# A change to a kernel

A Trainium2 kernel in raw Bass. Each change is traced through the code before it is run; then its result is given, and at the end why.

## The inputs

From the reference program:

~~~python
D_MODEL = 1024
BATCH = 1
SEQ = 256
DEPTH = 2
MLA_HEADS = 8
QK_NOPE = 64
QK_ROPE = 32
V_HEAD = 64
Q_LORA = 256
KV_LORA = 256
ROPE_THETA = 10000.0
ATTN_BLOCK = 128
SC_GROUPS = 8
SC_WIDTH = 512
SC_K = 3
CF_GROUPS = 8
CF_WIDTH = 512
CF_K = 31
GM_GROUPS = 4
GM_WIDTH = 512
GM_CHUNK = 128
N_BRANCH = 4
FFN_HIDDEN = -(-8 * D_MODEL // (3 * 256)) * 256
N_IN = Q_LORA + KV_LORA + QK_ROPE + 3 * SC_WIDTH + 2 * CF_WIDTH + 2 * GM_WIDTH + N_BRANCH * D_MODEL
EPS = 1e-6
CHUNK = 64
N_MEM = 256
NORM_EPS = 1e-6
NEG_INF = -1e30
RWKV_HEADS = 8
RWKV_HEAD_DIM = 64
RWKV_DIM = RWKV_HEADS * RWKV_HEAD_DIM
RWKV_DECAY_RANK = 64
RWKV_A_RANK = 64
RWKV_V_RANK = 32
RWKV_GATE_RANK = 128
RWKV_LNX_EPS = 1e-5 * RWKV_HEAD_DIM
RWKV_SIZES = (RWKV_DIM, RWKV_DIM, RWKV_DIM, RWKV_DECAY_RANK, RWKV_A_RANK, RWKV_GATE_RANK)
RWKV_COLS = sum(RWKV_SIZES)
DSA_HEADS = 8
DSA_HEAD_DIM = 64
DSA_DIM = DSA_HEADS * DSA_HEAD_DIM
IDX_HEADS = 8
IDX_DIM = 64
DSA_TOPK_MAX = 256
Q_BLOCK = 128
def setup_inputs(seed=0):
    out = dict(first_inputs(seed))
    for name, value in second_inputs(seed + 1).items():
        if name != "x":
            out[name + "_2"] = value
    return out
def setup_inputs(seed=0):
    import zlib
    import numpy as np
    out = dict(_drawn_inputs(seed))
    spreads = {}
    factors = {'mla_q_norm': 7.928,
     'mla_kv_norm': 5.704,
     'cf_conv_b': 2.674,
     'cf_ln_b': 4.345,
     'gm_ln_b': 3.812,
     'gm_bs': 5.0,
     'gate_b': 4.464,
     'norm_mix_2': 5.937,
     'rwkv_w2_2': 25.582,
     'rwkv_a0_2': 8.0,
     'rwkv_v0_2': 3.642,
     'rwkv_kk_2': 64.0,
     'rwkv_ka_2': 8.0,
     'rwkv_lnx_g_2': 64.0,
     'rwkv_lnx_b_2': 64.0,
     'dsa_q_norm_2': 55.007,
     'dsa_k_norm_2': 58.519,
     'idx_k_norm_2': 50.946,
     'norm_mem_2': 34.821,
     'mem_tok_norm_2': 31.7,
     'mem_q_norm_2': 33.262,
     'mem_k_norm_2': 33.202,
     'norm_ffn_2': 37.293,
     'moe_bias_2': 58.528,
     'rwkv_w0_2': 3.644}
    for name, (base, spread) in spreads.items():
        noise = np.random.default_rng([zlib.crc32(name.encode()), seed]).standard_normal(out[name].shape)
        drawn = base * np.exp(spread * noise) if base else spread * noise
        out[name] = jnp.asarray(drawn.astype(out[name].dtype))
    for name, factor in factors.items():
        out[name] = (out[name] * factor).astype(out[name].dtype)
    return out
~~~

## The kernel

This version passes the check below. Parts that the changes do not touch are left out, as marked.

~~~python
import numpy as np
from contextlib import ExitStack
import concourse.bass as bass
from concourse import mybir
S = 256
F32 = mybir.dt.float32
F32R = mybir.dt.float32r
I32 = mybir.dt.int32
U32 = mybir.dt.uint32
ALU = mybir.AluOpType
ACT = mybir.ActivationFunctionType
AXX = mybir.AxisListType.X
# ... lines 13 to 21 left out
NVEC = 2 * (sum(n for _, _, n in VECS1) + sum(n for _, _, n in VECS2)) + 2
# ... lines 23 to 31 left out
class Step:
    def __init__(self, kind):
        self.kind = kind
class Space:
    def __init__(self, v, i, free):
        self.v, self.i, self.free, self.out = v, i, free, "held"
class Ring:
    def __init__(self, views):
        self.views, self.now, self.i = views, [None] * len(views), 0
    def take(self):
        n = len(self.views)
        i = next(j % n for j in range(self.i, self.i + n) if self.now[j % n] is None or self.now[j % n].out != "held")
# ... lines 44 to 49 left out
    def next(self, name, inc=1):
        if name not in self.sem:
            self.sem[name] = self.ctx.enter_context(self.nc.semaphore(name))
            self.count[name] = 0
        self.count[name] += inc
        return self.sem[name], self.count[name]
# ... lines 56 to 58 left out
    def wait_ge(self, *signals):
        for sem, value in flat(signals):
            if self.seen.get(sem.name, 0) < value:
                self.e.wait_ge(sem, value)
                self.seen[sem.name] = value
# ... lines 64 to 67 left out
def flat(signals):
    r = []
    for s in signals:
        if isinstance(s, list):
            r += flat(s)
        elif s is not None:
# ... lines 74 to 126 left out
def build(nc, ctx, ins, out):
    P = Signals(nc, ctx)
# ... lines 129 to 138 left out
    VEC = sb("VEC", NVEC)
# ... lines 140 to 172 left out
    h2 = [pair(t[:, :]) for t in (HH, HL)]
    def vec(key, l, i=0, n=1):
        o = VO[key, l] + i
        return VEC[:, o:o + n]
    placed = [0]
    def big(off, *shape, dt=F32):
        n = int(np.prod(shape))
        assert off + n <= ARENA, (off, shape)
        placed[0] += 1
        v = nc.alloc_sbuf_tensor_at(f"b{placed[0]}_{off}", [128, n], dt, offset=arena_at + 4 * off)[:, :]
        if len(shape) == 1:
            return v
        if len(shape) == 2:
            return v.rearrange("p (a b) -> p a b", b=shape[1])
        if len(shape) == 3:
            return v.rearrange("p (a b c) -> p a b c", b=shape[1], c=shape[2])
        return v.rearrange("p (a b c d) -> p a b c d", b=shape[1], c=shape[2], d=shape[3])
    def big2(off, *shape):
        n = int(np.prod(shape))
        return [big(off, *shape, dt=F32R), big(off + n, *shape, dt=F32R)]
    def bc(ap, n):
        return ap.unsqueeze(1).broadcast_to([ap.shape[0], n, ap.shape[-1]])
    def kcols(split):
        return lambda k: (split[0][:, k, :], split[1][:, k, :])
    def step(kind):
        st = Step(kind)
        steps.append(st)
        return st
    def bank(ring):
        b = ring.take()
        b.ps = b.v
        b.full = None
        return b
    def a_bank(full=True):
        b = bank(Ab)
        b.at = b.i + 4
        if full:
            b.full = P.next(f"ps{b.at}_full")
        return b
    def emptied(b):
        b.out = P.next(f"ps{b.at}_out")
        return b.out
    units, marks = [], [0]
    class Slots:
        def __init__(self, views):
            self.slots, self.i = [], -1
            self.more(views, None)
        def more(self, views, after):
            for v in views:
                a = Step("slot")
                a.v, a.last = v, after
                self.slots.append(a)
        def take(self):
            self.i = (self.i + 1) % len(self.slots)
            return self.i, self.slots[self.i]
    def used_by(hi, lo, free):
        a = Step("use")
        a.hi, a.lo, a.free = hi, lo, free
        return a
    raws, splits = Slots(WF), Slots(list(zip(WH, WL)))
    HAS_UNITS = {"tile_gate", "tile_value", "tile_down", "first_units", "wide", "copy_rs", "up_gate", "shift_rs", "y_out", "copy", "glu", "times", "gelu", "gate1", "gate2", "merge", "add_x", "shift", "q", "values1", "values2",
                 "values3", "keys2", "mem_key", "mem_parts"}
    def unit(arr, b0, m, k0, k1):
        return unit_of(arr[b0:b0 + m, :, k0 * 128:k1 * 128].rearrange("b p n -> p b n"), m, (k1 - k0) * 128)
    def unit_of(src, m, n, rows=None):
        u = Step("unit")
        u.i = len(units)
        u.src, u.m, u.n, u.rows, u.gains = src, m, n, rows, None
        f, raw = raws.take()
# ... lines 242 to 248 stand in the diff
        u.buf = raw.v[:, 0:w]
        u.whi, u.wlo = [x[:, 0:w] for x in split.v]
        units.append(u)
        return u
    def chunks(kt):
        c = -(-kt // 8)
        cuts = [round(kt * i / c) for i in range(c + 1)]
        return list(zip(cuts, cuts[1:]))
    def piece(u, col, t, k0, k1):
        p = Step("piece")
        p.u, p.col, p.t, p.k0, p.k1 = u, col, t, k0, k1
        p.mark = P.next("gemm")
        u.free = p.mark
        return p
    def gemm(kind, banks, kt, rhs, rdy, fields, ending=False, closing=False):
        wide = SLOT // (kt * 128) if kt <= 4 else 1
        for n, blocks in enumerate(banks):
            st = step("gemm")
            st.kind = kind
            st.bk = bank(Gb)
            st.bk.at = st.bk.i
            st.kt, st.rhs, st.rdy, st.n = kt, rhs, rdy, n
            st.pieces, held = [], None
            cuts = chunks(kt)
            st.ends_last = n == 0 and len(cuts) > 1
            parts = [(t, c) for t in range(len(blocks)) for c in cuts]
            if st.ends_last:
                parts.sort(key=lambda a: a[1] == cuts[-1])
            for t, (k0, k1) in parts:
                arr, b = blocks[t]
                b0 = b - b % wide
                key = (id(arr), b0, k0)
                if held is None or held[0] != key:
                    held = (key, unit(arr, b0, wide, k0, k1))
                st.pieces.append(piece(held[1], (b - b0) * kt * 128, t, k0, k1))
            if closing:
                st.split_to = held[1].i + 1 + min(AHEAD, len(banks) - 1 - n)
            else:
                st.split_to = held[1].i + 1 + AHEAD + (ending and n == len(banks) - 1)
            st.bk.full = st.pieces[-1].mark
            fields(n, st)
            if st.bk.out == "held" and kind != "gelu":
                emptied(st.bk)
            yield
    def pairs(arr, b0, nb):
        return [[(arr, b) for b in range(i, min(i + 2, b0 + nb))] for i in range(b0, b0 + nb, 2)]
    def split(dst, src, rdy, fac=1.0):
        st = step("split")
        st.dst, st.src, st.rdy, st.fac = dst, src, rdy, fac
        st.hi, st.lo = P.next("sp_hi"), P.next("sp_lo")
        return [st.hi, st.lo]
    def sums(src, nt, fold=True):
        o = Step("sums")
        o.src, o.nt, o.bk, o.wait, o.end = src, nt, a_bank(full=False), [], None
        o.seen, o.total, o.fold = 0, None, fold
        return o
    def sums_part(o, sq, first, last):
        st = step("sums")
        st.o, st.sq, st.first, st.last, st.us, st.rdy = o, sq, first, last, (0, 1), sq.done
        o.end = st.done = P.next("sums")
        sq.sc.out = st.done
    def sums_half(o, sq, u):
        st = step("sums")
        st.o, st.sq, st.first, st.last, st.us, st.rdy = o, sq, False, u == 1, (u,), sq.done
        o.end = st.done = sq.sc.out = P.next("sums")
    def fold_in(o, sq):
        st = step("fold")
        st.sc, st.sq, st.before = o.total.sc, sq, o.total.done
        st.done = sq.sc.out = P.next("fold")
        o.total = st
# ... lines 319 to 333 left out
        st = step("square")
        st.sc, st.src, st.t0, st.rdy = Scr.take(), o.src[:, t0:t0 + 2, :], t0, rdy
        st.done = P.next("square")
        o.wait.append(st)
        sums_pe(o, keep)
    def mean_rs(src, nt, scale, eps, rdy, final=1.0, o=None):
        if o is None:
# ... lines 341 to 347 left out
        st = mean(o, scale, eps, final)
# ... lines 349 to 351 left out
        st = step("mean")
        st.o, st.scale, st.eps, st.final, st.sc = o, scale, eps, final, Scr.take()
        emptied(o.bk)
        st.rs = P.next("rs")
        return st
    def spread(mn):
        st = step("spread")
        st.bk, st.sc, st.rdy = a_bank(), mn.sc, mn.rs
        mn.sc.out = st.bk.full
        return st.bk
    def head_rs(kind, src, nt, scale, eps, rdy, fields, heads=2, floor=None):
# ... lines 363 to 378 left out
        for t0 in range(0, nt, 2):
            st = step(kind)
# ... lines 381 to 399 left out
    def rmsnorm(src, nt, gkey, l, dst, rdy, war=None, o=None):
        bk = yield from mean_rs(src, nt, 1.0 / (128 * nt), 1e-6, rdy, o=o)
        toks = {}
        for t in range(0, nt, 2):
            st = step("scaled")
            st.src, st.t, st.gains, st.bk, st.sc, st.rdy = src, t, [vec(gkey, l, t + u) for u in range(2)], bk, Scr.take(), rdy
# ... lines 406 to 422 left out
    def x_parts(p):
# ... lines 424 to 426 left out
        st = step("x_parts")
        st.p, st.gains = p, [vec(key, l, 2 * p + u) for u in range(2)]
        st.rdy = x_ready[p] if isinstance(x_ready[p], list) else [x_ready[p]] * 2
        st.dst = [d[:, 2 * p:2 * p + 2, :] for d in xg[0]]
        st.hi, st.lo = [P.next("xp_hi") for _ in range(2)], [P.next("xp_lo") for _ in range(2)]
        for u in range(2):
            xg_rdy[2 * p + u] = [st.hi[u], st.lo[u]]
        return st
    def x_low(xp, us=(0, 1)):
        if xp is not None:
# ... lines 437 to 442 left out
    class Wide:
        def __init__(self, kind, banks, rhs, rdy, kt=8):
            self.kind, self.jobs, self.kt = kind, [], kt
# ... lines 446 to 457 left out
        def part(self, k0, k1, job=None):
            for i, (b, us, pieces) in enumerate(self.jobs):
                if job not in (None, i):
                    continue
                st = step("wide")
                st.bk, st.pieces, st.k0, st.k1, st.rhs, st.rdy, st.kt = b, pieces, k0, k1, self.rhs, self.rdy, self.kt
                st.split_to = us[-1].i + 1
                if k1 == self.kt:
                    st.split_to = self.jobs[-1][1][-1].i + 1 + min(i + 1, AHEAD)
        def take_out(self, fields, raw, ahead=None):
            then = []
            for n, (b, us, pieces) in enumerate(self.jobs):
                st = step(self.kind + "_w")
                st.bk = b
                then.append(fields(n, st))
                if raw is not None:
                    raw_fields(st, raw)
                elif st.bk.out == "held":
                    emptied(st.bk)
                if n == ahead:
                    step("first_units").split_to = self.jobs[-1][1][-1].i + 1 + 2 * AHEAD
            while then:
                then = [g for g in [f() for f in then if f is not None] if g is not None]
    def raw_fields(st, raw):
        st.rsb = raw.rsb
# ... lines 483 to 485 left out
    def start(kind, banks, fields, parts, ahead=None):
        raw = Step("raw")
        raw.key, raw.l, _ = HEADS[stage_no[0]]
        if stage_no[0] == 0:
            tables = rope_tables(ins["positions"], VEC[:, NVEC - 2:NVEC - 1], (COS, SIN))
            next(tables)
            for p in range(4):
                x_low(x_parts(p))
                if p % 2:
                    step("first_units").split_to = AHEAD * (1 + p // 2)
            for p in range(4):
                x_squares(p)
        raw.rhs, raw.rdy = kcols(xg[0]), dict(xg_rdy)
        w = Wide(kind, banks, raw.rhs, raw.rdy)
# ... lines 500 to 507 left out
        if stage_no[0] == 0:
            made = list(tables)
            rope[0] = [rope_sin(st) for st in made]
# ... lines 511 to 514 left out
        st = step("rsb")
        st.bk, st.war = bk, list(rsb_read)
        rsb_read.clear()
        raw.rsb = emptied(st.bk)
        w.take_out(fields, raw, ahead)
        next_head()
        return raw
    def last_apart(banks):
        return banks[:-1] + [[b] for b in banks[-1]]
    def gemm_late(kind, banks, rhs, rdy, fields):
        w = Wide(kind, banks[:2], rhs, rdy)
# ... lines 526 to 530 left out
        yield from gemm(kind, banks[2:], 8, rhs, rdy, lambda n, st: fields(n + 2, st), True)
    def rest_raw(kind, banks, raw, fields):
        def f(n, st):
            fields(n, st)
            raw_fields(st, raw)
        yield from gemm(kind, banks, 8, raw.rhs, raw.rdy, f)
    def normed_x(raw):
        toks, before = {}, None
# ... lines 539 to 541 left out
        for t in range(0, 8, 2):
            st = step("scaled_rsb")
            st.t, st.gains, st.rdy, st.sc = t, [vec(raw.key, raw.l, t + u) for u in range(2)], raw.rsb, Scr.take()
# ... lines 545 to 547 left out
            if before is not None:
# ... lines 549 to 553 left out
    POST, ADDED = (0, 1, 2, 4, 6), (0, 6)
    def residual_rms(m, rdy, fac, o):
        mn = mean(o, fac * fac / 1024, 1e-6, fac)
        bk = spread(mn)
        step("first_units").split_to = len(units) + 4
# ... lines 559 to 594 left out
    def y_out(Y, key, l, war, ys, yd):
        last = []
        def f(n, st):
# ... lines 598 to 606 left out
            st.dst, st.gains, st.war = Y[:, st.t:st.t + st.w, :], [vec(key, l, st.t + u) for u in range(st.w)], war
# ... lines 608 to 619 left out
        st = step("load")
        st.dst, st.src, st.rdy, st.queue = dst, src, rdy, queue
        st.done = P.next("ld_" + slot, 16)
# ... lines 623 to 627 left out
    def attention(nh, q, kk, scale, v, dst, dv, rdy, nks=(256, 256), pen=None, own=None, late_sums=False):
        kept, turned, done = {}, {}, []
        paired = dv == 64
        def scores_of(h):
            st = Step("scores" if pen is None else "scores_pen")
# ... lines 633 to 635 left out
            if pen is None:
# ... lines 637 to 654 left out
        for h in range(nh + 2):
            if h < nh:
                if pen is None:
# ... lines 658 to 708 left out
        st = step("rope_sin")
        st.o, st.ang, st.done = table.o, table.ang, P.next("rope")
        return st.done
    rope = [None, []]
    def block1_mix(l):
# ... lines 714 to 747 left out
        raw = start("copy_rs", pairs(wa, 0, 4), to_c, POST)
        hd = {}
        def products0():
            yield from rest_raw("copy_rs", pairs(wb, 12, 4), raw, to_a)
            yield from rest_raw("copy_rs", pairs(wb, 0, 4), raw, to_b)
        def normed():
            hd.update((yield from normed_x(raw)))
# ... lines 755 to 841 left out
        def queries(cq, ck):
# ... lines 843 to 871 left out
            st.split_to = u.i + 1 + AHEAD
# ... lines 873 to 876 left out
        def rest():
# ... lines 878 to 913 left out
            st.split_to = u.i + 1 + AHEAD
# ... lines 915 to 999 left out
    def first_up(Wg, Wu, nt, F2, parts):
# ... lines 1001 to 1015 left out
        raw = start("up_gate", [[(Wg, j), (Wu, j)] for j in range(2)], to_f(0), parts, 1)
        late.clear()
        for _ in rest_raw("up_gate", [[(Wg, j), (Wu, j)] for j in range(2, nt)], raw, to_f(2)):
# ... lines 1019 to 1032 left out
    def block1_ffn(l):
# ... lines 1034 to 1037 left out
        tables, made = rope_tables(ins["positions_2"], VEC[:, NVEC - 1:NVEC], (COS2, SIN2)), []
        for n, _ in enumerate(gemm("y_out", last_apart(pairs(ins["w_ffn_out"][l], 0, 8)), 22, kcols(F2), fd, y_out(Y, "nfo", l, None, ys, yd), True)):
            if l and n < 3:
                made.append(next(tables))
            if l and n in (2, 3):
                rope[1].append(rope_sin(made[n - 1]))
# ... lines 1044 to 1051 left out
    after = []
# ... lines 1053 to 1076 left out
        st = step("mem_rs")
        st.bk, st.mn = spread(mn), mn
        mn.sc.out = st.done = emptied(st.bk)
        st.tokens = P.next("mem_tokens")
        mn.sc.out = [st.done, st.tokens]
        mem_rs["done"] = [st.done, st.tokens]
    def memory_unit(c, l, after):
        u = Step("unit")
        u.i = len(units)
        u.src, u.m, u.n, u.rows = ins["memT"][:, c * SLOT:(c + 1) * SLOT].rearrange("p (m n) -> p m n", m=1), 1, SLOT, None
        f, raw = raws.take()
        u.raw_after, raw.last, u.split_after = raw.last, u, used_by(None, None, after)
        u.raw, u.hi, u.lo, u.free = P.next(f"w_raw{f}", 16), P.next("w_hi"), P.next("w_lo"), None
        u.buf = raw.v[:, 0:SLOT]
        u.whi, u.wlo = [t[:, c * SLOT:(c + 1) * SLOT] for t in (HH, HL)]
        u.gains = [vec("mtok", l, 4 * c + i) for i in range(4)]
        units.append(u)
        return u
    def block2_mix(l):
# ... lines 1096 to 1118 left out
        raw = start("shift_rs", [[(w_in, 12)], [(w_in, 13)], [(w_in, 4), (w_in, 5)]], to_first, ADDED if l else POST, 0)
# ... lines 1120 to 1144 left out
        def projections():
# ... lines 1146 to 1182 left out
            side, parts, early = decays(), normed_x(raw), early() if l else iter(())
# ... lines 1184 to 1187 left out
            for n, _ in enumerate(rest_raw("shift_rs", [[(w_in, t), (w_in, t + 1)] for t in order], raw, lambda n, st: to_p(order[n], st))):
# ... lines 1189 to 1197 left out
        def rwkv():
# ... lines 1199 to 1261 left out
            def half(kind, g, n):
                st = step(kind)
# ... lines 1264 to 1320 left out
            for kind in ("g_out", "g_state"):
                for g in halves:
                    st = step(kind)
                    st.g, st.diag, st.bks = g, diag, []
                    for c in range(2 if kind == "g_out" or g.blk == 0 else 1):
# ... lines 1326 to 1366 left out
        def sparse():
# ... lines 1368 to 1391 left out
            def da_fields(st):
                st.gains, st.gain = [vec(keys[t], l) for t in range(st.t0, st.t0 + st.m)], None
# ... lines 1394 to 1440 left out
        def beside():
# ... lines 1442 to 1444 left out
            for st in steps[steps_of["gate2_at"]:]:
                if st.kind in HAS_UNITS:
                    st.split_to = min(st.split_to, us[0].i)
            step("mem_parts").split_to = us[1].i + 1
            mh.update({k: [us[k // 4].hi, us[k // 4].lo] for k in range(8)})
# ... lines 1450 to 1494 left out
        def key_fields(st):
            st.gains, st.gain = [mg.dst] * 2, mg.done
# ... lines 1497 to 1506 left out
    def block2_mem(l):
# ... lines 1508 to 1514 left out
        before = stage_end[0]
# ... lines 1516 to 1525 left out
        def values(g):
# ... lines 1527 to 1530 left out
            st.split_to = u.i + 1 + AHEAD
# ... lines 1532 to 1644 left out
        st = step("identity")
        st.IDR, st.TRI, st.TRIR, st.ONESR = IDR, TRI, TRIR, ONESR
        st.rdy, st.done = [rdy, moe["ld"]], P.next("moe_ident")
# ... lines 1648 to 1651 left out
        st = step("logits")
        st.p, st.bk, st.RTs, st.rt, st.x = p, moe["lg"], RTs, moe["rt"], xg[0]
        st.rdy = [xg_rdy[2 * p], xg_rdy[2 * p + 1]]
# ... lines 1655 to 1663 left out
    def block2_moe():
        tiles = []
        sums_pe(x_sums[0])
        st = step("mean_moe")
        st.o, st.RSM, st.scale, st.eps = x_sums[0], RSM, 1.0 / 1024, 1e-6
        emptied(st.o.bk)
        st.rs = P.next("rs")
        rs = st.rs
        logits(3)
        st = step("route")
        st.bk, st.rs, st.RSM, st.BI, st.ld = moe["lg"], rs, RSM, BI, moe["ld"]
        st.LG, st.M8, st.IX, st.IXF, st.OH, st.MASK, st.EX, st.GT = LG, M8, IX, IXF, OH, MASK, EX, GT
        emptied(st.bk)
        st.d, st.ex, st.mask = P.next("rt_d"), P.next("rt_exp"), P.next("route")
        rt = st
        st = step("gates")
        st.r, st.rs, st.RSM, st.EX, st.OH, st.GT = rt, rs, RSM, EX, OH, GT
        st = step("ranks")
        st.bk, st.MASK, st.TRIR, st.ONESR, st.RK, st.rdy = a_bank(), MASK, TRIR, ONESR, RK, [rt.mask, moe["idr"]]
        rk = emptied(st.bk)
        xt_turns(1)
        st = step("ranking")
        st.RK, st.REV, st.KEY, st.K8, st.PICK, st.TMP, st.EJ, st.EK, st.ROWS, st.IDF, st.IDI, st.rdy = RK, REV, KEY, K8, PICK, TMP, EJ, EK, ROWS, IDF, IDI, rk
        st.MASK, st.RKM, st.RKS = MASK, RKM, RKS
        st.rows, st.done = P.next("moe_rows"), P.next("moe_ranks")
        rows, ranks = st.rows, st.done
        raws.more([big(20736 + SLOT * i, SLOT) for i in range(6)], used_by(rows, None, None))
        splits.more([[big(26880 + 2 * SLOT * i + SLOT * z, SLOT, dt=F32R) for z in range(2)] for i in range(2)], used_by(None, None, rows))
# ... lines 1692 to 1728 left out
        def gather(i):
# ... lines 1730 to 1735 left out
            for k in range(0, 8, nk):
                if i == 0 and k >= 4:
                    step("first_units").split_to = len(units) + k // 2 - 1
                for z in range(2):
# ... lines 1740 to 1742 left out
                    if t.parted is not None:
# ... lines 1744 to 1749 left out
        def expert_unit(t, at):
            name, u, n = ("moe_up_a", at, 1024) if at < 16 else ("moe_up_b", at - 16, 768) if at < 24 else ("moe_down", at - 24, 1024)
            return unit_of(ins[name].rearrange("e u p n -> (e u p) n"), 1, n, (IDI[:, t.s, at:at + 1], rows))
# ... lines 1753 to 1756 left out
        def up_half(t, c, h):
# ... lines 1758 to 1763 left out
            st.split_to = u.i + 1 + AHEAD_TILE
# ... lines 1765 to 1768 left out
            if h == 0:
                st.sc, st.th = [Scr.take() for _ in st.bks], [P.next("tile_th") for _ in st.bks]
                t.gate_step = st
                if t.parted is not None:
                    st.sums, st.side, st.sum = Scr.take(), P.next("tile_side"), st.bks[t.parted].out
                    st.held = P.next("tile_held")
            else:
# ... lines 1776 to 1780 left out
                if t.parted is not None:
                    st.side, st.sum, st.made = P.next("tile_side"), st.bks[t.parted].out, P.next("tile_made")
                    t.gate_step.sums.out = t.gate_step.sc[t.parted].out = st.made
                t.f_done = [b.out for b in st.bks]
                if t.parted is not None:
                    t.f_done[t.parted] = st.made
        def turn_up(t, c):
            n = W[c] // 128
            t.turned[c] = []
            for m in range(t.n):
# ... lines 1791 to 1795 left out
                st.hi = P.next("tile_hi")
                lo = emptied(st.bk)
                t.turned[c].append(st.bk.full)
                for k in range(4 * c, 4 * c + n):
                    t.ft.setdefault(k, []).append([st.hi, lo])
        def down_part(t, at, bks, half, us, order, ending):
# ... lines 1802 to 1806 left out
            st.split_to = at[us[-1]].i + 1 + AHEAD_TILE
            if ending:
# ... lines 1809 to 1811 left out
                st.hi, t.dd[half] = [], []
                for b in bks:
                    b.full = st.pieces[-1].mark
                    st.hi.append(P.next("tile_d"))
                    t.dd[half].append([st.hi[-1], emptied(b)])
# ... lines 1817 to 1869 left out
        st = step("place_gates")
        st.TMP, st.PICK, st.RSM, st.GM, st.GT, st.done = TMP, PICK, RSM, GM, GT, P.next("moe_gates")
# ... lines 1872 to 1882 left out
        for i, s in enumerate(IN_TURN):
# ... lines 1884 to 1897 left out
            if p and p.s in WOVEN_WITH:
                down_expert(t, lambda: next_gathered(i))
                yield
                continue
# ... lines 1902 to 1921 left out
    def pe_program(e):
        E = Engine(e, own["pe"])
# ... lines 1924 to 1931 left out
        def gemm_step(st):
# ... lines 1933 to 1936 left out
            for p in st.pieces:
                E.wait_ge(p.u.hi)
                E.wait_ge(p.u.lo)
                for k in range(p.k0, p.k1):
# ... lines 1941 to 1944 left out
                    if st.ends_last:
                        first, end = first and p is st.pieces[0], end and p is st.pieces[-1]
                    r = product(st.bk.ps[:, p.t * S:(p.t + 1) * S], (p.u.whi[:, c], p.u.wlo[:, c]), st.rhs(k), first, end)
                r.then_inc(p.mark[0])
        def wide(st):
            E.wait_ge(st.bk.free)
            for p in st.pieces:
                E.wait_ge(p.u.hi)
                E.wait_ge(p.u.lo)
                for k in range(st.k0, st.k1):
                    E.wait_ge(st.rdy[k])
                    c = slice(p.col + k * 128, p.col + (k + 1) * 128)
                    r = product(st.bk.ps[:, p.t * S:(p.t + 1) * S], (p.u.whi[:, c], p.u.wlo[:, c]), st.rhs(k), k + p.t == 0, k + 1 == st.kt and p is st.pieces[-1])
# ... lines 1958 to 2002 left out
        def values1(st):
            E.wait_ge(st.rdy)
            for g, (pa, pb) in enumerate(st.pieces):
                u = pa.u
                E.wait_ge(u.hi)
                E.wait_ge(u.lo)
                for tb, p in enumerate((pa, pb)):
                    E.wait_ge(st.bks[tb].free)
                    o = st.bks[tb].ps[:, g * S:(g + 1) * S].rearrange("p (h n) -> p h n", h=4)
                    for k in range(2):
                        w = [x.rearrange("p (h k n) -> p h k n", h=4, k=2)[:, :, k, 64:128] for x in (u.whi, u.wlo)]
                        r = product(o, [x[:, tb * 128:(tb + 1) * 128] for x in st.rhs(k)], w, k == 0, k == 1)
                    r.then_inc(p.mark[0])
        def rows_of_weights(st):
            E.wait_ge(st.rdy)
            for k0, (pa, pb) in zip(st.k0s, st.pieces):
                u = pa.u
                E.wait_ge(u.hi)
                E.wait_ge(u.lo)
                for tb, p in enumerate((pa, pb)):
                    E.wait_ge(st.bks[tb].free)
                    for k in (k0, k0 + 1):
                        c = slice((k - k0) * 512, (k - k0 + 1) * 512)
                        r = product(st.bks[tb].ps[:, :], [x[:, tb * 128:(tb + 1) * 128] for x in st.rhs(k)], (u.whi[:, c], u.wlo[:, c]),
# ... lines 2027 to 2283 left out
                mm(st.bk.ps[:, b * 128:(b + 1) * 128], t.SEL[:, b, c], st.IDR)
            for b in range(2):
                r = mm(st.bk.ps[:, S:S + 2], t.SEL[:, b, c].bitcast(F32), st.GM[:, t.s, b, :], b == 0, b == 1)
            r.then_inc(st.bk.full[0])
        def gather(st):
            t = st.t
            w = 128 * t.places
            E.wait_ge(t.sel, st.xt)
            E.wait_ge(st.bk.free)
            for i in range(st.nk):
                k = st.k + i
                for b in range(2):
                    r = mm(st.bk.ps[:, i * w:(i + 1) * w], st.XT[st.z][:, b, k * 128:(k + 1) * 128], t.SEL[:, b, 0:w], b == 0, b == 1)
            r.then_inc(st.bk.full[0])
        def tile_up(st):
            for b in st.bks:
                E.wait_ge(b.free)
            for p in st.pieces:
                E.wait_ge(st.t.xg[2 * (p.k0 // st.t.nk):2 * (p.k0 // st.t.nk) + 2])
                E.wait_ge(p.u.hi)
                E.wait_ge(p.u.lo)
                for k in range(p.k0, p.k1):
                    c = slice((k - p.k0) * st.w, (k - p.k0 + 1) * st.w)
                    for m, b in enumerate(st.bks):
                        x0 = st.t.col + m * 128
                        if m == st.t.parted:
                            for w in (p.u.whi, p.u.wlo):
                                r = mm(b.ps[:, 0:st.w], st.XG[0][:, k, x0:x0 + 128], w[:, c], k == 0 and w is p.u.whi, k == 7 and w is p.u.wlo)
                            continue
                        r = product(b.ps[:, 0:st.w], [x[:, k, x0:x0 + 128] for x in st.XG], (p.u.whi[:, c], p.u.wlo[:, c]), k == 0, k == 7)
                r.then_inc(p.mark[0])
        def tile_turn(st):
            E.wait_ge(st.rdy)
            E.wait_ge(st.bk.free)
            w = 64 if st.parted else 128
            for i in range(st.n):
                r = turn(st.bk.ps[:, i * 128:i * 128 + w], st.F[0:w, i * 128:(i + 1) * 128])
            r.then_inc(st.bk.full[0])
        def tile_down(st):
            for b in st.bks:
                E.wait_ge(b.free)
            for p in st.pieces:
                E.wait_ge(p.u.hi)
                E.wait_ge(p.u.lo)
                for k, at in p.k0:
                    for m, b in enumerate(st.bks):
                        E.wait_ge(st.t.ft[k][m])
                        if m == st.t.parted:
                            for w in (p.u.whi, p.u.wlo):
                                r = mm(b.ps[:, :], st.FT[m][0][:, k, :], w[:, at:at + 512], k == st.first and w is p.u.whi, k == st.end and w is p.u.wlo)
                            continue
                        r = product(b.ps[:, :], [x[:, k, :] for x in st.FT[m]], [x[:, at:at + 512] for x in (p.u.whi, p.u.wlo)], k == st.first, k == st.end)
                r.then_inc(p.mark[0])
        def scatter(st):
            t, n = st.t, st.n
            E.wait_ge(t.dd[n // 2], t.sides)
            E.wait_ge(st.bk.free)
            for u in range(2):
                f = slice((2 * n + u) * 128, (2 * n + u + 1) * 128)
                for m in range(t.n):
                    for z in range(2):
                        r = mm(st.bk.ps[:, u * S:(u + 1) * S], st.DD[m][z][:, f], t.SELT[m], m + z == 0, m + z == t.n)
            r.then_inc(st.bk.full[0])
        table = dict(xt_turn=xt_turn, ranks=ranks, pick=pick, gather=gather, tile_gate=tile_up, tile_value=tile_up, tile_turn=tile_turn,
                     tile_down=tile_down, scatter=scatter, wide=wide, copy_rs=gemm_step, up_gate=gemm_step, shift_rs=gemm_step, y_out=gemm_step, sums=sums_step, spread=spread, hsums=hsums, kk_norm=hspread, y_norm=hspread, gain_norm=hspread, kr_rope=kr_rope, q=gemm_step, q_turn=q_turn,
                     values1=values1, values2=rows_of_weights, values3=rows_of_weights, conv_mean=conv_mean, scores=scores, scores_rs=scores, scores_two=scores_two, att_turn=att_turn,
                     att_out=att_out, att_outs=att_outs, gm_mix=gm_mix, decay=decay, v_low=v_low, v_mix=v_mix, rw_bonus=rw_bonus, g_turn=g_turn, g_product=g_product, g_low=g_low, g_w=g_w,
                     g_double=g_double, g_merge_z=g_merge_z, g_merge=g_merge, g_solve=g_solve, g_out=g_out, g_state=g_state, state=state, y_state=y_state, y_center=y_center,
                     keys2=gemm_step, keys2_turn=keys2_turn, rope2=rope2, index=index, logits=logits, copy=gemm_step, mem_key=gemm_step, glu=gemm_step, times=gemm_step,
                     gelu=gemm_step, gate1=gemm_step, gate2=gemm_step, merge=gemm_step, add_x=gemm_step, shift=gemm_step)
# ... lines 2354 to 2364 stand in the diff
                if u.gains is None:
                    e.activation(u.whi, u.buf, ACT.Copy).then_inc(u.hi[0])
                    continue
                E.wait_ge(t_vec)
                for i, g in enumerate(u.gains):
                    ins = e.activation(u.whi[:, i * S:(i + 1) * S], u.buf[:, i * S:(i + 1) * S], ACT.Copy, scale=g)
                ins.then_inc(u.hi[0])
            made[0] = max(made[0], min(upto, len(units)))
        def load(st):
            if st.queue == "act":
                E.wait_ge(st.rdy)
                e.dma_start(st.dst, st.src).then_inc(st.done[0], 16)
        def split_step(st):
            E.wait_ge(st.rdy)
            e.activation(st.dst[0], st.src, ACT.Copy, scale=st.fac).then_inc(st.hi[0])
        def square(st):
            E.wait_ge(st.rdy)
            E.wait_ge(st.sc.free)
            e.activation(pair(st.sc.v), st.src, ACT.Square).then_inc(st.done[0])
        def x_parts(st):
            E.wait_ge(t_vec)
            for u in range(2):
                E.wait_ge(st.rdy[u])
                e.activation(st.dst[0][:, u, :], x3[:, 2 * st.p + u, :], ACT.Copy, scale=st.gains[u]).then_inc(st.hi[u][0])
        def v_first(st):
            E.wait_ge(st.rdy)
            e.activation(st.dst, st.src, ACT.Copy).then_inc(st.done[0])
        def rsb(st):
            E.wait_ge(st.war)
            E.wait_ge(st.bk.full)
            e.activation(RSB[:, :], st.bk.ps[:, 0:S], ACT.Copy).then_inc(st.bk.out[0])
        def y_out(st):
            E.wait_ge(st.war, t_vec)
            E.wait_ge(st.sq.sc.free)
            E.wait_ge(st.bk.full)
            w = st.w * S
            e.activation(st.sq.sc.v[:, st.at:st.at + w], st.bk.ps[:, 0:w], ACT.Square).then_inc(st.sq.done[0])
            for u in range(st.w):
                ins = e.activation(st.dst[:, u, :], st.bk.ps[:, u * S:(u + 1) * S], ACT.Copy, scale=st.gains[u])
            ins.then_inc(st.bk.out[0])
        def up_gate(st):
            s = st.sc.v
            E.wait_ge(st.gp)
            e.activation(s[:, S:2 * S], s[:, 0:S], ACT.Tanh, scale=0.5).then_inc(st.th[0])
        def hsums(st):
            E.wait_ge(st.rdy)
            E.wait_ge(st.sc.free)
            e.activation(pair(st.sc.v[:, 0:st.m * S]), st.src, ACT.Square).then_inc(st.sq[0])
        def copy(st):
            E.wait_ge(st.war)
            E.wait_ge(st.bk.full)
            e.activation(st.dst, st.src, ACT.Copy).then_inc(st.bk.out[0])
        def glu(st):
            E.wait_ge(st.sc.free)
            E.wait_ge(st.bk.full)
            e.activation(st.sc.v, st.bk.ps[:, :], ACT.Tanh, scale=0.5).then_inc(st.bk.out[0])
        def q(st):
            E.wait_ge(st.bk.full)
            e.activation(st.QT[0:96, 2 * st.p:2 * st.p + 2, :], pair(st.bk.ps[0:96, :]), ACT.Copy).then_inc(st.bk.out[0])
        def values1(st):
            for tb, b in enumerate(st.bks):
                E.wait_ge(b.full)
                e.activation(st.V[:, tb, :], b.ps[:, :], ACT.Copy).then_inc(b.out[0])
        def values3_out(st):
            E.wait_ge(st.war, st.m)
            for tb, b in enumerate(st.bks):
                E.wait_ge(b.full)
                e.activation(st.V[:, tb, :], b.ps[:, :], ACT.Copy, scale=st.rs[:, tb:tb + 1]).then_inc(b.out[0])
        def mem_rs_row(st):
# ... lines 2434 to 2606 left out
        def gather(st):
            if st.t.parted is not None:
# ... lines 2609 to 2621 left out
        def tile_gate(st):
            E.wait_ge(st.t.sides)
            for m, b in enumerate(st.bks):
                E.wait_ge(st.sc[m].free)
                E.wait_ge(b.full)
                if m == st.t.parted:
# ... lines 2628 to 2632 left out
                    continue
                e.activation(st.sc[m].v[:, 0:st.w], b.ps[:, 0:st.w], ACT.Tanh, scale=st.t.GC[m][:, 0:1]).then_inc(st.th[m][0])
        def tile_value(st):
            if st.t.parted is not None:
# ... lines 2637 to 2640 left out
        def tile_turn(st):
            E.wait_ge(st.war)
            E.wait_ge(st.bk.full)
            if st.parted:
                v = st.bk.ps[:, 0:128 * st.n].rearrange("p (k n) -> p k n", n=128)
                e.activation(st.FT[0][:, :, 0:64], v[:, :, 0:64], ACT.Copy).then_inc(st.hi[0])
                return
            e.activation(row(st.FT[0]), st.bk.ps[:, 0:128 * st.n], ACT.Copy).then_inc(st.hi[0])
        def tile_down(st):
            if st.ending:
                E.wait_ge(st.war)
                for m, b in enumerate(st.bks):
                    E.wait_ge(b.full)
                    e.activation(st.DD[m][0], b.ps[:, :], ACT.Copy).then_inc(st.hi[m][0])
# ... lines 2655 to 2661 left out
        for st in steps:
            if st.kind in HAS_UNITS:
                high_parts(st.split_to)
            if st.kind in table:
                table[st.kind](st)
    def dve_program(e):
        E = Engine(e, own["dve"])
        made = [0]
        rs_end = [None]
        def low_parts(upto):
            for u in units[made[0]:upto]:
                E.wait_ge(u.hi)
                if u.split_after is not None:
                    E.wait_ge(u.split_after.free)
                if u.gains is None:
                    e.tensor_tensor(u.wlo, u.buf, u.whi.bitcast(F32), SUB).then_inc(u.lo[0])
                    continue
                E.wait_ge(t_vec)
                for i, g in enumerate(u.gains):
                    part = slice(i * S, (i + 1) * S)
                    ins = stt(u.wlo[:, part], u.buf[:, part], g, u.whi[:, part].bitcast(F32), MUL, SUB)
                ins.then_inc(u.lo[0])
            made[0] = max(made[0], min(upto, len(units)))
        def tt(o, a, b, op):
            return e.tensor_tensor(o, a, b, op)
        def ts(o, a, s1, s2, op0, op1=None):
            if s2 is None:
# ... lines 2689 to 2692 left out
        def rsqrt(dst, src, scale, eps, w, done, final=1.0, floor=None, out=None):
# ... lines 2694 to 2697 left out
            if floor is None:
# ... lines 2699 to 2701 left out
            if out is not None:
# ... lines 2703 to 2714 left out
            if done is None:
# ... lines 2716 to 2726 left out
        def split_step(st):
            E.wait_ge(st.rdy)
            E.wait_ge(st.hi)
# ... lines 2730 to 2746 left out
        def scaled(st):
# ... lines 2748 to 2751 left out
            for u in range(2):
                ins = stt(s3[:, u, :], st.src[:, st.t + u, :], st.gains[u], st.bk.ps[:, 0:S], MUL, MUL)
            ins.then_inc(st.done[0])
        def x_low(st):
            xp = st.xp
            for u in st.us:
                E.wait_ge(xp.hi[u])
                stt(xp.dst[1][:, u, :], x3[:, 2 * xp.p + u, :], xp.gains[u], xp.dst[0][:, u, :].bitcast(F32), MUL, SUB).then_inc(xp.lo[u][0])
        def scaled_rsb(st):
# ... lines 2761 to 2763 left out
            for u in range(2):
                ins = stt(s3[:, u, :], x3[:, st.t + u, :], st.gains[u], RSB[:, :], MUL, MUL)
# ... lines 2766 to 2819 left out
        def conv(st):
# ... lines 2821 to 2823 left out
            for t in range(4):
                if k == 0:
                    conv_at[t] = E.tick(ts(CY[:, t, :], CA[:, t, 0:S], vec("cfw", l, t), vec("cfb", l, t), MUL, ADD))
                    continue
# ... lines 2828 to 3054 left out
        def gain_norm(st):
# ... lines 3056 to 3058 left out
            for u in range(st.m):
                ins = stt(st.src[:, st.t0 + u, :], st.src[:, st.t0 + u, :], st.gains[u], ps3[:, u, :], MUL, MUL)
# ... lines 3061 to 3260 left out
        def ranking(st):
# ... lines 3262 to 3268 left out
            for c0, c1, rows in ((0, 16, 2048.0), (16, 24, 1024.0), (24, 35, 1408.0)):
                n = E.tick(stt(st.IDF[:, :, c0:c1], st.EK.unsqueeze(2).broadcast_to([128, 8, c1 - c0]), rows, bc(st.ROWS[:, 0:c1 - c0], 8), MUL, ADD))
            E.wait_ge(n)
            e.tensor_copy(st.IDI.rearrange("p j n -> p (j n)"), st.IDF.rearrange("p j n -> p (j n)")).then_inc(st.rows[0])
# ... lines 3273 to 3302 left out
        def choose(st):
            t = st.t
            E.wait_ge(st.rdy, st.war)
            for b in range(2):
                w = 128 * t.n if t.parted is None else 128 * t.parted + 64
                for i, s in enumerate(t.chosen):
                    ins = ts(t.SEL[:, b, 128 * i:128 * i + w], st.IOTA[:, 0:w], st.RKS[:, s, b:b + 1], None, ALU.is_equal)
                if t.parted is not None:
# ... lines 3311 to 3317 left out
        def tile_gate(st):
            for m, b in enumerate(st.bks):
                v = st.sc[m].v[:, 0:st.w]
                if m == st.t.parted:
                    u, v = st.sums.v[0:64, 0:st.w], v[0:64, :]
                    E.wait_ge(st.side)
                    tt(u, u, b.ps[0:64, 0:st.w], ADD).then_inc(b.out[0])
                    E.wait_ge(st.th[m])
                    stt(v, v, 1.0, u, ADD, MUL).then_inc(st.held[0])
                    continue
                E.wait_ge(st.th[m])
                stt(v, v, 1.0, b.ps[:, 0:st.w], ADD, MUL).then_inc(b.out[0])
        def tile_value(st):
            E.wait_ge(st.t.sides, st.war)
            for m, b in enumerate(st.bks):
                E.wait_ge(st.a.bks[m].out)
                if m == st.t.parted:
                    u = st.a.sums.v[0:64, 0:st.w]
                    E.wait_ge(st.a.held, st.side)
                    tt(u, u, b.ps[0:64, 0:st.w], ADD).then_inc(b.out[0])
                    E.wait_ge(b.out)
                    stt(st.FF[m][0:64, :], u, st.t.GC[m][0:64, 1:2], st.a.sc[m].v[0:64, 0:st.w], MUL, MUL).then_inc(st.made[0])
                    continue
                E.wait_ge(b.full)
                stt(st.FF[m], b.ps[:, 0:st.w], st.t.GC[m][:, 1:2], st.a.sc[m].v[:, 0:st.w], MUL, MUL).then_inc(b.out[0])
        def tile_turn(st):
            E.wait_ge(st.hi)
            if st.parted:
                v = st.bk.ps[:, 0:128 * st.n].rearrange("p (k n) -> p k n", n=128)
                tt(st.FT[0][:, :, 64:128], v[:, :, 0:64], st.FT[0][:, :, 0:64].bitcast(F32), SUB).then_inc(st.bk.out[0])
                return
            tt(row(st.FT[1]), st.bk.ps[:, 0:128 * st.n], row(st.FT[0]).bitcast(F32), SUB).then_inc(st.bk.out[0])
        def tile_down(st):
            if st.ending:
                for m, b in enumerate(st.bks):
                    E.wait_ge(st.hi[m])
                    tt(st.DD[m][1], b.ps[:, :], st.DD[m][0].bitcast(F32), SUB).then_inc(b.out[0])
        table = dict(ranks=ranks, choose=choose, gather=gather, tile_gate=tile_gate, tile_value=tile_value, tile_turn=tile_turn,
                     tile_down=tile_down, scatter=add_x_step, identity=identity, mean_moe=mean_moe, ranking=ranking, gates=gates, place_gates=place_gates,
                     split=split_step, x_low=x_low, scaled_rsb=scaled_rsb, copy_rs=copy_rs, copy_rs_w=copy_rs, shift_rs=shift_rs, shift_rs_w=shift_rs,
                     up_gate=up_gate, up_gate_w=up_gate, up_rs=up_rs,
                     mem_key=mem_key, mem_rs=mem_tokens, fold=fold, mean=mean, hrs=hrs, scaled=scaled, res_scale=res_scale, residual=residual, kr_rope=kr_rope, glu=glu, conv=conv,
                     conv_mean=conv_mean, conv_z=conv_z, conv_y=conv_y, q_turn=q_turn, scores=scores, scores_rs=scores_rs, scores_pen=scores_pen, att_out=att_out, att_outs=att_outs, times=times,
                     short=short, gelu=gelu, gm_gelu=gelu, gelu_end=gelu_end, gm_stats=gm_stats, gm_root=gm_root, gm_norm=gm_norm, gm_mix=gm_mix, half_bias=half_bias, merge=merge, add_x=add_x_step, add_x_w=add_x_step,
                     rope_table=rope_table, shift=shift, rw_low=rw_low, decay=decay, cumsum=cumsum, v_low=v_low, v_mix=v_mix,
                     mem_gain=mem_gain, kk=kk, kk_norm=head_scaled, y_norm=head_scaled, gain_norm=gain_norm, rw_decay=rw_decay, rw_new_key=rw_new_key,
                     rw_receptance=rw_receptance, rw_keys=rw_keys, rw_keys_end=rw_keys_end, rw_bonus=rw_bonus, g_product=g_product, g_low=g_low,
                     g_diag=g_diag, g_double=g_double, g_merge=g_merge, g_state=g_state, g_out=g_out, state=state, y_state=y_state, y_center=y_center,
                     y_gate=y_gate, rope2=rope2, index=index, index_mask=index_mask, top8=top8, penalty=penalty, route=route)
        for st in steps:
            if st.kind in HAS_UNITS:
                low_parts(st.split_to)
            if st.kind in table:
                table[st.kind](st)
    def pool_program(e):
        E = Engine(e, own["pool"])
        E.wait_ge(E.tick(e.memset(RS[:, 144:192], -0.5)))
        def mean(st):
            E.wait_ge(st.o.bk.out)
            e.tensor_tensor(st.sc.v[:, 2:4], RS[:, 0:2], RS[:, 144:146], ALU.pow).then_inc(st.rs[0])
        def mean_moe(st):
            E.wait_ge(st.o.bk.out)
            e.tensor_tensor(st.RSM, RS[:, 0:2], RS[:, 144:146], ALU.pow).then_inc(st.rs[0])
        def gm_root(st):
            E.wait_ge(st.mean)
            e.tensor_tensor(st.root.v[:, 0:2], RS[:, 0:2], RS[:, 144:146], ALU.pow).then_inc(st.done[0])
        def zeros(st):
            E.wait_ge(st.rdy)
            e.memset(st.CA[:, :, :], 0.0).then_inc(st.ca[0])
            e.memset(st.ZS[:, :, :], 0.0).then_inc(st.zs[0])
        def zero2(st):
            E.wait_ge(st.rdy)
            e.memset(st.CP[:, :, 0:1], 0.0).then_inc(st.done[0])
        def load(st):
            if st.queue == "pool":
# ... lines 3393 to 3399 stand in the diff
            if u.rows is not None:
                E.wait_ge(u.rows[1])
                E.wait_ge(u.raw_after.hi)
                E.wait_ge(u.raw_after.lo)
                e.indirect_dma_start(u.buf, None, u.src, bass.IndirectOffsetOnAxis(ap=u.rows[0], axis=0)).then_inc(u.raw[0], 16)
    def sp_program(e):
        E = Engine(e, own["sp"])
        e.dma_start(VEC[:, :], ins["vecs"]).then_inc(t_vec[0], 16)
        for i in range(4):
            e.dma_start(X[:, i * 512:(i + 1) * 512], ins["xT"][:, i * 512:(i + 1) * 512]).then_inc(t_x[i][0], 16)
        for u in units:
            if u.i == 4:
                e.dma_start(CST[:, :], ins["cst"]).then_inc(t_cst[0], 16)
            if u.rows is not None:
                continue
            if u.raw_after is not None:
                E.wait_ge(u.raw_after.hi)
                E.wait_ge(u.raw_after.lo)
            e.dma_start(u.buf.rearrange("p (m n) -> p m n", n=u.n), u.src).then_inc(u.raw[0], 16)
        for i in range(4):
            E.wait_ge(x_ready[i])
            e.dma_start(out[:, i * 512:(i + 1) * 512], X[:, i * 512:(i + 1) * 512]).then_inc(t_out[i][0], 16)
        for i in range(4):
            E.wait_ge(t_out[i])
    with nc.Block() as block:
        @block.tensor
        def _(e):
            pe_program(e)
        @block.scalar
        def _(e):
            act_program(e)
        @block.vector
        def _(e):
            dve_program(e)
        @block.gpsimd
        def _(e):
            pool_program(e)
        @block.sync
        def _(e):
            sp_program(e)
def constants():
    c = np.zeros((128, NCST), np.float32)
    i = np.arange(128)
    c[:, 0:128] = np.eye(128)
    c[:, 128:256] = 1.0
    c[:, 256:384] = (i[:, None] // 64) == (i[None, :] // 64)
    for m in range(64, 96):
        if m < 80:
            c[m + 16, 384 + m] = -1.0
        else:
            c[m - 16, 384 + m] = 1.0
    for m in range(128):
        if m % 64 < 32:
            c[m + 32, 512 + m] = -1.0
        else:
            c[m - 32, 512 + m] = 1.0
    t, j = i[:, None] % 64, np.arange(64)[None, :]
    c[:, 640:768] = np.concatenate([j > t, j >= t], 1)
    c[:, 768:832] = (t > j) & (t // 16 == j // 16)
    c[:, 832:896] = (j > t) & (t // 16 == j // 16)
    c[:, 896:960] = (t > j) & (t // 32 == j // 32) & (t // 16 != j // 16)
    c[:, 960:1024] = (t > j) & (t // 32 != j // 32)
    c[:, 1024:1280] = (np.arange(256) % 64 != 0)[None, :]
    c[:, 1280:1344] = np.tile(np.eye(64), (2, 1))
    c[:, 1344:1352] = np.arange(8)[None, :]
    return c
INV1 = [0x3f800000, 0x3f0ff59a, 0x3ea1e89b, 0x3e361887, 0x3dcccccd, 0x3d6655c3, 0x3d0186e2, 0x3c91ad39, 0x3c23d70a, 0x3bb8449c,
        0x3b4f3e37, 0x3ae91528, 0x3a83126f, 0x3a136a16, 0x39a5cb5f, 0x393a7753]
INV2 = [0x3f800000, 0x3f3ff911, 0x3f0ff59a, 0x3ed7e89b, 0x3ea1e89b, 0x3e72d423, 0x3e361887, 0x3e088d77, 0x3dcccccd, 0x3d99940d,
        0x3d6655c2, 0x3d2cba15, 0x3d0186e3, 0x3cc2434f, 0x3c91ad39, 0x3c5a7bf2, 0x3c23d70a, 0x3bf5b9b0, 0x3bb8449c, 0x3b8a2e77,
# ... lines 3470 to 3546 left out
def kernel(**inputs):
# ... lines 3548 to 3551 left out
    ins = {k: nc.dram_tensor("in_" + k, a.shape, mybir.dt.from_np(a.dtype), kind="ExternalInput").ap() for k, a in arrays.items()}
    out = nc.dram_tensor("out_x", (128, 2048), F32, kind="ExternalOutput").ap()
# ... lines 3554 to 3557 left out
~~~

## The check

Each version is built for the chip and then run in the instruction-level simulator with its race detector on. The run must end, and the outputs must be finite and agree with the reference within bounds. A version can fail by a data race, a semaphore race, a deadlock, NaN or inf, wrong values, a read of memory that it has not written, or a refusal by the build. The simulator fills memory that was never written with NaN and refuses most reads of bytes that still belong to an earlier tile.

## Change 1, to the kernel above

~~~diff
--- before.py
+++ after.py
@@ -242,7 +242,7 @@
         _, split = splits.take()
         u.raw_after, u.split_after, raw.last, split.last = raw.last, split.last, u, u
         u.raw = P.next(f"w_raw{f}" if rows is None else f"w_rows{f}", 16)
-        u.hi = P.next("w_hi")
+        u.hi = P.next("w_hi_pool" if rows is None else "w_hi")
         u.lo = P.next("w_lo")
         u.free = None
         w = u.m * u.n
@@ -2354,11 +2354,15 @@
         for st in steps:
             if st.kind in table:
                 table[st.kind](st)
+    def on_pool(u):
+        return u.rows is None and u.gains is None
     def act_program(e):
         E = Engine(e, own["act"])
         made = [0]
         def high_parts(upto):
             for u in units[made[0]:upto]:
+                if on_pool(u):
+                    continue
                 E.wait_ge(u.raw)
                 if u.split_after is not None:
                     E.wait_ge(u.split_after.free)
@@ -3393,7 +3397,19 @@
                 E.wait_ge(st.rdy)
                 e.dma_start(st.dst, st.src).then_inc(st.done[0], 16)
         table = dict(zeros=zeros, zero2=zero2, load=load, mean=mean, mean_moe=mean_moe, gm_root=gm_root)
+        made = [0]
+        def high_parts(upto):
+            for u in units[made[0]:upto]:
+                if not on_pool(u):
+                    continue
+                E.wait_ge(u.raw)
+                if u.split_after is not None:
+                    E.wait_ge(u.split_after.free)
+                e.tensor_copy(u.whi, u.buf).then_inc(u.hi[0])
+            made[0] = max(made[0], min(upto, len(units)))
         for st in steps:
+            if st.kind in HAS_UNITS:
+                high_parts(st.split_to)
             if st.kind in table:
                 table[st.kind](st)
         for u in units:
~~~

### Trace

1. The diff, hunk by hunk.
- Hunk 1: `u.hi` in `unit_of` comes from semaphore `w_hi_pool` when `rows is None`, and from `w_hi` otherwise. `memory_unit` is untouched and keeps `w_hi`.
- Hunk 2: `on_pool(u)` is added; ACT's `high_parts` skips such units, so their writes to `u.whi` (the WH slots) and their waits on `u.raw` and `split_after.free` leave ACT.
- Hunk 3: Pool gets its own `made` and `high_parts`, with `e.tensor_copy(u.whi, u.buf)` incrementing `u.hi[0]`, called for steps in `HAS_UNITS` with `st.split_to`.

2. Does every unit get exactly one writer, under the name its readers wait for? There are three classes.
- `unit_of` with rows None and gains None: name `w_hi_pool`, `on_pool` true, written by Pool.
- `unit_of` with rows: name `w_hi`, written by ACT.
- `memory_unit`: rows None, gains a list of four vecs, `on_pool` false, name `w_hi`, written by ACT.

Name and writer agree in all three. A mismatch would need gains set after `unit_of`; no printed line does that. The `st.gains` lines belong to steps, not units.

3. Are the counts monotone in execution order? `P.next` hands out 1, 2, 3... at creation, and `units.append(u)` follows in the same function. Pool walks `units[made:upto]` in index order, so its first copy gives `w_hi_pool` 1, the second 2, and the last gives the number of Pool units. ACT walks the same list and increments `w_hi` for memory units, then row units, in list order. Each semaphore has one incrementing engine. PE, DVE, SP and Pool wait on the `(sem, value)` pair in `u.hi`, so no wait still holds the old name. `seen` is keyed by `sem.name`, so the two counters cannot mask one another.

4. Raw buffer. Pool waits `u.raw`, reads `u.buf`, then increments hi. SP reloads the slot after `E.wait_ge(u.raw_after.hi)` and `raw_after.lo`. DVE's `low_parts` waits `u.hi` and reads `u.buf`; raw completion reaches it through Pool as it formerly did through ACT. The increment on `w_raw{f}` for the next load follows Pool's wait for the previous value, since hi comes after it. When a memory unit takes slot f, ACT waits that value, and SP issued the load only after the preceding Pool unit's hi and lo. Closed for data and for the semaphore.

5. Split buffer. `u.whi` of a reused slot is overwritten after `split_after.free`, the PE mark of that unit's last piece. PE waits hi and lo before those matmuls, so the mark also covers DVE's read of the old `whi` in its subtraction. At the border with expert units, ACT writes a slot last filled by Pool: it waits `split_after.free`, and PE had waited Pool's hi. Closed.

6. Operands. Both are SBUF: `u.buf` from WF, `u.whi` from WH, same width `w = m*n`, 128 partitions. The Trainium skill lists `tensor_copy` among GPSIMD's operations, and forbids it only PSUM, which is absent here. Does the cast F32 to F32R round as ACT's did? `wlo = buf - whi.bitcast(F32)` takes whatever `whi` holds, so the sum hi + lo stays close to the weight if the output dtype rounding happens on Pool as on the other engines. The Trainium skill does not say how GPSIMD rounds to float32r. That leaves a small risk.

7. Neighbours on Pool. The new copies stand beside `mean`, `gm_root`, memsets and DMA starts. `mean` reads RS and writes `sc.v`; none of those in the step loop touches WF or WH. The skill's warning on Q7 cores concerns reading partitions another core wrote in the preceding Pool instruction; the copy's input comes from DMA behind a semaphore, and its mapping is per partition. No dependence on these neighbours in the step loop arises.

8. Can Pool block the others? For step s, ACT formerly made the same two waits at the same place. `split_after.free` is marked by PE at a step before s, or ACT itself would have hung there; PE reaches it after steps below s, which Pool has already passed. First trip: the `first_units` with `split_to = AHEAD` has units with no `split_after`, so only `u.raw` from SP is awaited. Middle trip: a `gemm` step with `split_to = held.i + 1 + AHEAD` waits a unit AHEAD of the present one, whose split slot was released by earlier pieces. `mean` then waits `o.bk.out` from DVE at its own step, and DVE waits on Pool's hi only for units up to a `split_to` at or before that step. These orders nest.

9. Could an old Pool step wait on something produced by a later step? Formerly an idle Pool could sit in `zeros`, `zero2` or a pool-queue `load` harmlessly; now that would hold back weights. Signals named in `st.rdy` are normally made at an earlier step, but `Wide` creates its pieces in its constructor before the `wide` steps. The creation sites of these loads and zeros are left out, so no cycle can be shown.

10. The indirect DMAs stand after the step loop. In the MoE part Pool now visits `tile_gate`, `tile_down` and others, with row units in range. `if not on_pool(u): continue` precedes the wait on `u.raw`, so Pool does not wait for a DMA that it has yet to issue. Of the MoE unit creators, only `expert_unit` is printed, with rows. Once the earlier ordinary units are copied, Pool falls through to the indirect loop. There `raw_after.hi` may be Pool's own `w_hi_pool`, already issued, so that wait is met. For later row units it is ACT's `w_hi`, and ACT follows the issued loads in order. No cycle in the printed lines.

11. Lost side effects. PE waiting on ACT's `w_hi` used to imply that earlier ACT steps were finished. Could a reader have leaned on that? Printed ACT products carry their own signals: `st.hi`, `st.done`, `bk.out`, `sq.done`, `th`. WAR cases carry `sc.free`, `st.war`, `bk.free`. MoE tile steps keep ACT's hi. Many handlers are left out, so a hidden dependence remains possible but unshown.

12. Weighing. One further semaphore is added; the total cannot be formed. No fault is certain. The riskiest new access is Pool's write of a reused `whi`, closed by `E.wait_ge(u.split_after.free)`; the riskiest progress point is the indirect loop behind the step loop, closed by `if not on_pool(u): continue`. Residual doubt lies in steps 9 and 11. The forecast is a pass, with deadlock as the leading alternative.

Verdict before the run: it passes the check (chance of passing: 70 in 100).

### Result

The version passed the check. It also gave the right result on a Trainium2 chip.

## Why change 1 passed

A near version failed with a semaphore race:

~~~text
SemaphoreRace: Activation (I-22872) increments semaphore 112:w_hi from 376 to 377 and is not ordered after SP (I-35954)'s wait for it >= 375, which can be met by Pool (I-32901) (incremented it to 375) and also by this update: on hardware the wait may pass after either.
~~~

From that version to this one:

~~~diff
--- before.py
+++ after.py
@@ -243,5 +243,5 @@
         u.raw_after, u.split_after, raw.last, split.last = raw.last, split.last, u, u
         u.raw = P.next(f"w_raw{f}" if rows is None else f"w_rows{f}", 16)
-        u.hi = P.next("w_hi")
+        u.hi = P.next("w_hi_pool" if rows is None else "w_hi")
         u.lo = P.next("w_lo")
         u.free = None
~~~

The easiest place to break was the completion count of `u.hi`. With the copies split between two engines, one counter would have two incrementers. The near version had exactly that: `u.hi = P.next("w_hi")` for all units, with Pool copying the plain ones and Activation the rest. Its message shows Pool (I-32901) bringing `w_hi` to 375 and Activation (I-22872) taking it from 376 to 377, with SP's wait for 375 (I-35954) not ordered before the latter. That wait is likely `E.wait_ge(u.raw_after.hi)` in SP's unit loop, though the message does not name the line.

The rule comes from the message: when one engine's increment brings the count to the awaited value, another engine's increment that can also meet the wait must be ordered after that wait or after the increments that the wait counted. Activation and Pool walk `units` separately, so nothing printed orders that pair.

This version uses `P.next("w_hi_pool" if rows is None else "w_hi")`, matched by `return u.rows is None and u.gains is None`. Pool alone increments `w_hi_pool`. Activation alone increments `w_hi`, for row units and for the units of `memory_unit`, which keeps its own `P.next("w_hi")`. Each engine follows list order, so value n means its nth unit. In the kernel before the change, Activation was the only incrementer. Slot reuse stays closed by `E.wait_ge(u.split_after.free)` on whichever engine writes.

The trace in hindsight. Step 3 decided it with "Each semaphore has one incrementing engine", resting on the three classes of step 2. It did not spell out what a shared name would cause; the near version's run shows that. One reason in step 8 does not hold: that PE marks `split_after.free` "at a step before s, or ACT itself would have hung there". A `gemm` step can hold several units, and PE can mark an earlier piece of step s while ACT waits in that same step, so the absence of a hang does not place the mark before s. Step 8's first trip, "units with no `split_after`", is a guess, since AHEAD and the number of split slots are not printed. Steps 9 and 11 left doubts over unprinted handlers and creation sites. The passing run showed no deadlock and no race, which settles both for this build in the simulator. The separate chip run gave the right result, which also answers step 6 on the float32r output of Pool's copy for these inputs.

To carry over. When part of a series of producers moves to another engine, check that each completion semaphore still has one incrementing engine, or increments ordered as the rule above asks, and that the condition choosing its name picks the same units as the condition choosing the writer, including units built by a second creator such as `memory_unit`.
